# A change to a kernel

A Trainium2 kernel in raw Bass. Each change is traced through the code before it is run; then its result is given, and at the end why.

## The inputs

From the reference program:

~~~python
D_MODEL = 1024
BATCH = 1
SEQ = 256
DEPTH = 1
EPS = 1e-6
GDN_HEADS = 4
GDN_DK = 128
GDN_DV = 128
CONV_K = 4
CHUNK = 64
SWA_HEADS = 8
SWA_DH = 64
DILATED_BRANCHES = ((128, 1), (512, 4), (2048, 16))
SWA_BLOCK = 128
REL_BUCKETS = 32
REL_MAX_DIST = 2048
N_EXPERTS = 32
TOP_K = 4
D_FF = D_MODEL
SWIGLU_LIMIT = 7.0
SWIGLU_ALPHA = 1.702
MOE_BLOCK = 256
IN_WIDTHS = (GDN_HEADS * GDN_DK, GDN_HEADS * GDN_DK, GDN_HEADS * GDN_DV, GDN_HEADS * GDN_DV,
             GDN_HEADS, GDN_HEADS, SWA_HEADS * SWA_DH, SWA_HEADS * SWA_DH, SWA_HEADS * SWA_DH)
IN_DIM = sum(IN_WIDTHS)
CONV_DIM = 2 * GDN_HEADS * GDN_DK + GDN_HEADS * GDN_DV
MIX_WIDTH = GDN_HEADS * GDN_DV + SWA_HEADS * SWA_DH
kernel_name = 'hymba_gdn_dilated_swa_moe'
_drawn_inputs = setup_inputs
def setup_inputs(seed: int = 0) -> dict:
    key = jax.random.key(seed)
    ks = jax.random.split(key, 18)
    f32 = jnp.float32
    L = DEPTH
    nrm = jax.random.normal
    dt = jnp.exp(jax.random.uniform(ks[5], (L, GDN_HEADS), f32, math.log(1e-3), math.log(1e-1)))
    return {
        'x': nrm(ks[0], (BATCH, SEQ, D_MODEL), f32),
        'norm1_w': 1.0 + 0.05 * nrm(ks[1], (L, D_MODEL), f32),
        'w_in': nrm(ks[2], (L, D_MODEL, IN_DIM), f32) * D_MODEL ** -0.5,
        'conv_w': nrm(ks[3], (L, CONV_K, CONV_DIM), f32) * CONV_K ** -0.5,
        'a_log': jnp.log(jax.random.uniform(ks[4], (L, GDN_HEADS), f32, 1.0, 16.0)),
        'dt_bias': dt + jnp.log(-jnp.expm1(-dt)),
        'gdn_norm_w': 1.0 + 0.05 * nrm(ks[6], (L, GDN_DV), f32),
        'q_norm_w': 1.0 + 0.05 * nrm(ks[7], (L, SWA_DH), f32),
        'k_norm_w': 1.0 + 0.05 * nrm(ks[8], (L, SWA_DH), f32),
        'rel_bias': 0.5 * nrm(ks[9], (REL_BUCKETS, SWA_HEADS), f32),
        'w_out': nrm(ks[10], (L, MIX_WIDTH, D_MODEL), f32) * MIX_WIDTH ** -0.5,
        'norm2_w': 1.0 + 0.05 * nrm(ks[11], (L, D_MODEL), f32),
        'w_router': nrm(ks[12], (L, D_MODEL, N_EXPERTS), f32) * D_MODEL ** -0.5,
        'b_router': 0.01 * nrm(ks[13], (L, N_EXPERTS), f32),
        'w_gate_up': nrm(ks[14], (L, N_EXPERTS, D_MODEL, 2 * D_FF), f32) * D_MODEL ** -0.5,
        'b_gate_up': 0.01 * nrm(ks[15], (L, N_EXPERTS, 2 * D_FF), f32),
        'w_down': nrm(ks[16], (L, N_EXPERTS, D_FF, D_MODEL), f32) * D_FF ** -0.5,
        'b_down': 0.01 * nrm(ks[17], (L, N_EXPERTS, D_MODEL), f32),
    }
def setup_inputs(seed=0):
    import zlib
    import numpy as np
    out = dict(_drawn_inputs(seed))
    spreads = {}
    factors = {'k_norm_w': 4.171, 'b_gate_up': 8.0, 'b_down': 8.0}
    for name, (base, spread) in spreads.items():
        noise = np.random.default_rng([zlib.crc32(name.encode()), seed]).standard_normal(out[name].shape)
        drawn = base * np.exp(spread * noise) if base else spread * noise
        out[name] = __import__('jax').numpy.asarray(drawn.astype(out[name].dtype))
    for name, factor in factors.items():
        out[name] = (out[name] * factor).astype(out[name].dtype)
    return out
~~~

## The kernel

This version passes the check below. Parts that the changes do not touch are left out, as marked.

~~~python
import math
from contextlib import ExitStack
import concourse.bass as bass
import numpy as np
from concourse import mybir
ALU = mybir.AluOpType
ACT = mybir.ActivationFunctionType
AX_X = mybir.AxisListType.X
F32 = mybir.dt.float32
I32 = mybir.dt.int32
U32 = mybir.dt.uint32
P = 128
EPS = 1e-6
HG, DK = 4, 128
# ... lines 15 to 70 left out
def z_bank(user):
    return LATE_UNITS[user] if user in LATE_UNITS else 5 + RING.index(user) % 3
class Tally:
    def __init__(self, eng, sem):
        self.eng, self.sem, self.n = eng, sem, 0
    def mark(self, ins):
        ins.then_inc(self.sem, 1)
        self.n += 1
    def step(self, ins):
        self.mark(ins)
        self.eng.wait_ge(self.sem, self.n)
def hybrid_layer(nc, x, norm1_w, w_in, conv_w, a_log, dt_bias, gdn_norm_w, q_norm_w, k_norm_w,
                 rel_bias, w_out, norm2_w, w_router, b_router, w_gate_up, b_gate_up, w_down,
                 b_down, dist_table, out):
    S, D = x.shape[1], x.shape[2]
    T = S // P
    KT = D // P
# ... lines 88 to 90 left out
    MAXB = N_EXP + (S * TOP_K - N_EXP) // SLOTS + 1
    assert T == 2 and D == 1024 and w_in.shape[2] == C_SWA + 3 * HS * DH
    NB_MAX = MAXB - 1
    TW = S + P
    with ExitStack() as ctx:
        def sb(name, shape, dt=F32):
            return ctx.enter_context(nc.sbuf_tensor(name, shape, dt))
        def sem(name):
            return ctx.enter_context(nc.semaphore(name))
        SLOT = 2048
        ZPAD, ZSWA, MATS = 12 * (S + 4), 3 * T * 512, 6 * 512
        store = sb("store", [P, 4 * SLOT + ZPAD + ZSWA + MATS + 12 * SLOT])
        REST = 4 * SLOT + ZPAD + ZSWA + MATS
        END = REST + 8 * SLOT
        SIDE = END + 2 * SLOT
        assert ZPAD + ZSWA + MATS >= 4 * SLOT + 1024
        flow = sb("flow", [P, T * D + 2 * SLOT + T * D + 12 * S])
        hx = flow[:, 0:T * D].rearrange("p (t d) -> p t d", t=T)
        extra = flow[:, T * D:T * D + 2 * SLOT]
        arena = flow[:, T * D + 2 * SLOT:2 * T * D + 2 * SLOT]
        arena1 = arena.rearrange("p (t d) -> p t d", t=T)
        arena2 = store[:, END:END + KT * S].rearrange("p (k s) -> p k s", k=KT)
        zswa = store[:, 4 * SLOT + ZPAD:4 * SLOT + ZPAD + ZSWA].rearrange("p (u n) -> p u n", n=512)
        qkT = sb("qkT", [P, 2, HS // 2, S])
        zpad = store[:, 4 * SLOT:4 * SLOT + ZPAD].rearrange("p (c s) -> p c s", c=12)
        conv = flow[:, 2 * T * D + 2 * SLOT:].rearrange("p (c s) -> p c s", c=12)
        bias = store[:, SIDE:SIDE + SLOT].rearrange("p (h s) -> p h s", h=HS)
        gate = store[:, SIDE + SLOT:SIDE + SLOT + D].rearrange("p (t n) -> p t n", t=T)
        sc = store[:, SIDE + SLOT + D:SIDE + 2 * SLOT].rearrange("p (g n) -> p g n", g=2)
        pt = extra[:, 0:D].rearrange("p (g n) -> p g n", g=2)
        mats = store[:, REST - MATS:REST].rearrange("p (m n) -> p m n", n=512)
        ident = sb("ident", [P, P])
        ones = sb("ones", [P, P])
# ... lines 124 to 131 left out
        wba = gate[:, 0, S:S + KT * N_EXP].rearrange("p (k n) -> p k n", k=KT)
# ... lines 133 to 136 left out
        nrows = rows_sel[0:2 * KT, :]
        w12 = sb("w12", [P, 2 * KT])
        w2p = sb("w2p", [P, KT])
        nrm = sb("nrm", [P, 8, 32])
        rel = sb("rel", [REL_BUCKETS + 1, HS])
        parity = sb("parity", [1, MAXB], I32)
# ... lines 143 to 151 stand in the diff
        ug = arena1[:, 0, :].rearrange("p (t n) -> p t n", t=T)
        a1m = arena.rearrange("p (m n) -> p m n", n=512)
        zpm = store[:, 4 * SLOT:4 * SLOT + 6 * 512].rearrange("p (m n) -> p m n", n=512)
        MAT = [dict(N=mats[:, 3 * t + 0], L=mats[:, 3 * t + 1], A=mats[:, 3 * t + 2],
                    D=zpm[:, 3 * t + 0], E=zpm[:, 3 * t + 1], F=zpm[:, 3 * t + 2],
# ... lines 157 to 161 left out
        wout = store[:, REST + 4 * SLOT:REST + 8 * SLOT].rearrange("p (k n) -> p k n", n=D)
        bgu = store[:, REST - 512:REST]
        cv = flow[:, 2 * T * D + 2 * SLOT:].rearrange("p (m n) -> p m n", n=512)
# ... lines 165 to 167 left out
        actT_last, SGT_last, yb_last = pad, xgT[:, 0:S], sg
        yb = qk[:, 0]
        wr = yb[:, 0:KT * N_EXP].rearrange("p (k e) -> p k e", e=N_EXP)
        bdn = store[:, REST - 1024:REST - 512]
        SGT = qk[:, 1, 0:S]
        SEL = [qk[:, 1, S:S + P], rows_sel[:]]
        chosen = SEL
        oh_cur = qk[:, 1, S + T * SLOTS:S + T * SLOTS + SLOTS]
# ... lines 176 to 179 left out
        tables = store[0:N_EXP, REST - 1024:REST - 512]
# ... lines 181 to 192 left out
        rmT = r3[0:N_EXP, S:2 * S].rearrange("e (t n) -> e t n", t=T)
# ... lines 194 to 199 left out
        bank = [ctx.enter_context(nc.psum_tensor(f"bank{i}", [P, 512], F32)) for i in range(8)]
        swa_s = [bank[5], bank[6]]
        fd_dram = nc.dram_tensor("bias_by_distance", [HS, P, TW], F32, kind="Internal").ap()
        ld_x = [sem(f"ld_x{t}") for t in range(T)]
        ld_nrows, ld_w2p, ld_ba, ld_small, ld_rel = (
            sem(n) for n in ("ld_nrows", "ld_w2p", "ld_ba", "ld_small", "ld_rel"))
        ld_win = [sem(f"ld_win{i}") for i in range(4)]
        ld_first = sem("ld_first")
        ld_wout, ld_wr, ld_moe = sem("ld_wout"), sem("ld_wr"), sem("ld_moe")
        ld_tile = [sem(f"ld_tile{i}") for i in range(6)]
        ld_extra, ld_side = sem("ld_extra"), sem("ld_side")
        ld_end = [sem(f"ld_end{i}") for i in range(len(END_PIECES))]
        st_dist, ld_bias, st_out = sem("st_dist"), sem("ld_bias"), sem("st_out")
# ... lines 213 to 219 stand in the diff
        dec_dve, dec_act, g_ready, ug_ready = sem("dec_dve"), sem("dec_act"), sem("g_ready"), sem("ug_ready")
        gc_psum, gcrow_psum, gap_ready, e_ready = (
            sem(n) for n in ("gc_psum", "gcrow_psum", "gap_ready", "e_ready"))
        swa_sq, swa_ss, swa_root, swa_normed = sem("swa_sq"), sem("swa_ss"), sem("swa_root"), sem("swa_normed")
        qkT_psum = sem("qkT_psum")
# ... lines 225 to 253 left out
        CONV_AT = {1: 4, 2: 6, 3: 0, 4: 2, 5: 8, 6: 10}
# ... lines 255 to 257 left out
        def slot_at(slot, odd=0):
            if slot < 4:
                return slot * SLOT + odd * 4 * SLOT
            if slot < 8:
                return REST + (slot - 4) * SLOT + odd * 8 * SLOT
            return REST + (slot - 4) * SLOT
        def piece(j):
            at = slot_at(2 * (j % 4))
            return store[:, at:at + 2 * SLOT].rearrange("p (k n) -> p k n", n=512)
        def heads(ap, h=HG):
            return ap.rearrange("p (h n) -> p h n", h=h)
        def wide(cols, n):
            return cols.unsqueeze(2).to_broadcast([cols.shape[0], cols.shape[1], n])
        def each_head(mask):
            return mask.unsqueeze(1).to_broadcast([P, HG, P])
# ... lines 273 to 282 left out
        def tile_dst(tile, odd=0):
            return store[:, bass.ds(slot_at(2 * tile, odd), 2 * SLOT)]
# ... lines 285 to 287 left out
        def half_dst(half, odd):
            return store[:, bass.ds(slot_at(4 * half, odd), 4 * SLOT)]
        side = tile_dst(3, 1)
        @block.sync
        def _(sp):
            sp.dma_start(hx[:, 0, :], x[0, 0:P, :]).then_inc(ld_x[0], 16)
            sp.dma_start(hx[:, 1, :], x[0, P:2 * P, :]).then_inc(ld_x[1], 16)
            c0 = PIECES[0]
            sp.dma_start(piece(0)[:, 0:4], win[:, 0:4, c0:c0 + 512]).then_inc(ld_first, 16)
            sp.dma_start(piece(0)[:, 4:], win[:, 4:, c0:c0 + 512]).then_inc(ld_win[0], 16)
            sp.wait_ge(consts, 1)
# ... lines 299 to 301 left out
            for j, c0 in enumerate(PIECES):
                if j == 0:
                    continue
                if j >= 4:
                    sp.wait_ge(z_psum, 2 * (j - 4) + 3)
                sp.dma_start(piece(j), win[:, :, c0:c0 + 512]).then_inc(ld_win[j % 4], 16)
                if j == 3:
                    sp.wait_ge(dist_ready, 1)
                    sp.dma_start(fd_dram, fdist.unsqueeze(1).to_broadcast([HS, P, TW])).then_inc(st_dist, 16)
                if j == 4:
                    sp.wait_ge(st_dist, 16)
                    sp.dma_start(bias[:], bass.AP(fd_dram.tensor, S - 1 - P, [[TW - 1, P], [P * TW, HS], [1, S]])
                                 ).then_inc(ld_bias, 16)
                    sp.dma_start(wout, w_out[0].rearrange("(k p) n -> p k n", p=P)).then_inc(ld_wout, 16)
            for i in (3, 0, 1, 2):
                sp.wait_ge(z_psum, 2 * (3 if i == 3 else 4 + i) + 3)
                sp.dma_start(tile_dst(i), expert_tile(slice(0, 1), i)).then_inc(ld_tile[i], 16)
            sp.wait_ge(ld_tile[2], 16)
            sp.dma_start(tile_dst(2, 1), expert_tile(slice(1, 2), 2)).then_inc(ld_tile[2], 16)
            sp.dma_start(extra[:, D:], expert_tile(slice(1, 2), 4)[:, D:]).then_inc(ld_extra, 16)
# ... lines 322 to 326 left out
            sp.dma_start(side[:, 0:SLOT], expert_tile(slice(1, 2), 3)[:, 0:SLOT]).then_inc(ld_side, 16)
            sp.wait_ge(o_psum, 6)
            sp.wait_ge(gdn_dve, DVE_DONE[1, 12])
            sp.dma_start(tile_dst(1, 1), expert_tile(slice(1, 2), 1)).then_inc(ld_tile[1], 16)
# ... lines 331 to 333 left out
            for c in range(2):
                rows = slice(2 * N_EXP + N_EXP * c, 3 * N_EXP + N_EXP * c)
# ... lines 336 to 338 left out
            sp.dma_start(side[:, SLOT:], expert_tile(slice(1, 2), 3)[:, SLOT:]).then_inc(ld_tile[3], 16)
            sp.wait_ge(gdn_psum, PE_DONE[1, 13])
            sp.dma_start(tile_dst(0, 1), expert_tile(slice(1, 2), 0)).then_inc(ld_tile[0], 16)
            sp.dma_start(extra[:, 0:D], expert_tile(slice(1, 2), 4)[:, 0:D]).then_inc(ld_extra, 16)
            sp.wait_ge(w_used, 1)
            sp.dma_start(tile_dst(5), expert_tile(slice(0, 1), 5)).then_inc(ld_tile[5], 16)
            sp.wait_ge(h_psum, 2 * T)
            sp.dma_start(tile_dst(4), expert_tile(slice(0, 1), 4)).then_inc(ld_tile[4], 16)
# ... lines 347 to 352 left out
            def load_rows(m):
                for i in range(4):
                    sp.wait_ge(wgu_used, 4 * m + i - 3)
                    sp.wait_ge(ld_tile[i], 16 * m + 16)
                    sp.dma_start(tile_dst(i, (m + 1) % 2), expert_tile(slice(m + 1, m + 2), i)).then_inc(ld_tile[i], 16)
            def load_early():
                load_rows(1)
                sp.wait_ge(wdn_used, 1)
                sp.dma_start(tile_dst(4), expert_tile(slice(2, 3), 4)).then_inc(ld_tile[4], 16)
                sp.wait_ge(wdn_used, 2)
                sp.dma_start(tile_dst(5), expert_tile(slice(1, 2), 5)).then_inc(ld_tile[5], 16)
                load_rows(2)
                sp.wait_ge(wdn_used, 3)
                sp.dma_start(extra[:], expert_tile(slice(2, 3), 5)).then_inc(ld_extra, 16)
                sp.wait_ge(wdn_used, 4)
                sp.dma_start(tile_dst(5), expert_tile(slice(3, 4), 5)).then_inc(ld_tile[5], 16)
                load_rows(3)
                sp.wait_ge(wdn_used, 5)
                sp.dma_start(tile_dst(4), expert_tile(slice(3, 4), 4)).then_inc(ld_tile[4], 16)
# ... lines 372 to 388 left out
            sp.wait_ge(consts, 20)
# ... lines 390 to 410 left out
            dst, src = [tile_dst(i, odd) for i in range(2)], [expert_tile(bass.ds(e_last, 1), 4 + i) for i in range(2)]
            sp.wait_ge(wgu_used, 4 * three_less + 6)
            for i, f in enumerate(END_PIECES):
                half, last = f // 4, (END_PIECES + (KT,))[i + 1] - f
                c = slice(f % 4 * D, (f % 4 + last) * D)
                sp.dma_start(dst[half][:, c], src[half][:, c]).then_inc(ld_end[i], 16)
            for t in range(T):
                sp.wait_ge(out_left, t + 1)
                sp.dma_start(out[0, t * P:(t + 1) * P, 0:512], hx[:, t, 0:512]).then_inc(st_out, 16)
# ... lines 420 to 422 left out
        def _(pool):
            c = Tally(pool, consts)
            c.mark(pool.memset(wba[:], 0.0))
            c.mark(pool.memset(ones[:], 1.0))
            c.mark(pool.memset(ident[:], 0.0))
# ... lines 428 to 432 left out
            c.mark(pool.affine_select(ident[:], ident[:], [[-1, P]], ALU.not_equal, 1.0, base=0,
                                      channel_multiplier=1))
            c.mark(pool.memset(zpad[:, :, 0:CONV_K - 1], 0.0))
            c.mark(pool.affine_select(ucum[:], ones[:], [[1, P]], ALU.is_ge, 0.0, base=0,
                                      channel_multiplier=-1))
            c.mark(pool.affine_select(ustr[:], ones[:], [[1, P]], ALU.is_gt, 0.0, base=0,
# ... lines 439 to 451 left out
                                      [[16, P // 16], [0, 16]], ALU.is_ge, FAR, base=15,
                                      channel_multiplier=-1))
            c.mark(pool.affine_select(m_out[:].rearrange("p (b n) -> p b n", n=16),
                                      m_out[:].rearrange("p (b n) -> p b n", n=16),
                                      [[-16, P // 16], [0, 16]], ALU.is_gt, FAR, base=-15,
# ... lines 457 to 462 stand in the diff
                if u < 2:
                    pool.wait_ge(l2_psum, u + 1)
                else:
                    pool.wait_ge(swa_ss, u - 1)
                sq.mark(pool.tensor_tensor(sc[:, u % 2], zswa[:, u], zswa[:, u], ALU.mult))
# ... lines 468 to 470 left out
        def _(act):
            act.dma_start(nrows[0:KT, :], norm1_w.rearrange("a (k p) -> (a k) p", p=P)).then_inc(ld_nrows, 16)
            act.dma_start(nrows[KT:2 * KT, :], norm2_w.rearrange("a (k p) -> (a k) p", p=P)).then_inc(ld_nrows, 16)
            act.dma_start(rel[0:REL_BUCKETS, :], rel_bias).then_inc(ld_rel, 16)
            act.wait_ge(consts, 1)
            st = Tally(act, act_step)
            act.wait_ge(consts, 8)
            st.mark(act.activation(nrm[:, 0, 8:9], col[:, 2:3], ACT.Sqrt))
            xs = Tally(act, x_sq)
            for t in range(T):
                act.wait_ge(ld_x[t], 16)
                st.step(act.activation(junk[:, t, :], hx[:, t, :], ACT.Square, accum_out=nrm[:, 0, t:t + 1]))
                xs.mark(act.activation(nrm[:, 1, t:t + 1], nrm[:, 0, t:t + 1], ACT.Sqrt, bias=col[:, 0:1],
                                       scale=1.0 / D))
            small = [(gd[:, 0, 0], a_log.to_broadcast([P, HG])),
                     (gd[:, 1, 0], dt_bias.to_broadcast([P, HG])),
# ... lines 487 to 491 left out
                     (brt[:], b_router.to_broadcast([P, N_EXP]))]
            act.wait_ge(ld_first, 16)
            for dst, src in small:
                act.dma_start(dst, src).then_inc(ld_small, 16)
            z = Tally(act, z_evac)
            def evac(u):
                act.wait_ge(z_psum, {1: 1, 0: 2}.get(u, u + 1))
                src = bank[z_bank(u)]
                if u == 0:
                    z.mark(act.copy(baT, src[:, 0:S]))
                elif u <= 6:
                    act.wait_ge(consts, 10)
                    z.mark(act.copy(zpad[:, CONV_AT[u]:CONV_AT[u] + 2, 3:3 + S],
                                    src[:].rearrange("p (c s) -> p c s", c=2)))
                elif u <= 12:
                    z.mark(act.copy(zswa[:, u - 7], src[:]))
                else:
                    z.mark(act.copy(gate[:, u - 13], src[:]))
            def flip(u):
# ... lines 511 to 513 left out
                z.mark(act.activation(qkT[:, a, :, t * P:(t + 1) * P],
                                      heads(bank[z_bank(f"f{u}")][:]), ACT.Copy,
                                      scale=col[:, 17 + a:18 + a]))
            si = Tally(act, silu_ready)
            def silu(u):
                act.wait_ge(conv_ready, u)
                v = conv[:, CONV_AT[u]:CONV_AT[u] + 2, :]
                si.mark(act.activation(v, v, ACT.Silu))
            l2q = Tally(act, l2_sq)
            def square(u):
                act.wait_ge(silu_ready, si.n)
                v = conv[:, CONV_AT[u]:CONV_AT[u] + 2, :].rearrange("p c s -> p (c s)")
                l2q.mark(act.activation(L2_SQ[u - 1], v, ACT.Square))
            da = Tally(act, dec_act)
            er = Tally(act, e_ready)
            def decays(t):
                act.wait_ge(gap_ready, 2 + t)
# ... lines 531 to 537 stand in the diff
            st.step(act.activation(gd[:, 10:12], gd[:, 3:5], ACT.Abs))
            st.step(act.activation(gd[:, 10:12], gd[:, 10:12], ACT.Exp, scale=-1.0))
            da.mark(act.activation(gd[:, 0, 0], gd[:, 0, 0], ACT.Exp))
            da.mark(act.activation(gd[:, 10:12], gd[:, 10:12], ACT.Ln, bias=1.0))
            silu(1)
            square(1)
            evac(2)
            silu(2)
            square(2)
            evac(3)
            silu(3)
            square(3)
            evac(4)
# ... lines 551 to 559 left out
            evac(5)
# ... lines 561 to 569 left out
            evac(6)
# ... lines 571 to 574 left out
            def square_half(t, hf):
                act.wait_ge(h_ready, 2 * t + hf + 1)
                c = slice(hf * 512, (hf + 1) * 512)
                st.step(act.activation(hn[:, t, c], hx[:, t, c], ACT.Square,
                                       accum_out=nrm[:, 0, 2 * t + hf:2 * t + hf + 1]))
            def h_left(t):
# ... lines 581 to 583 left out
                hl.mark(act.copy(hnT[:, 0:4], heads(bank[TURN_BANK[2 * t]][:])))
# ... lines 585 to 592 left out
            def h_normed(t):
                act.wait_ge(h_rstd, t + 1)
                hnr.mark(act.activation(hn[:, t, :].rearrange("q (h i p) -> q h i p", h=2, i=4),
                                        hx[:, t, :].rearrange("q (h p i) -> q h i p", h=2, i=4), ACT.Copy,
# ... lines 597 to 602 left out
            for kind, a, s in ORDER:
                if kind == "z":
                    evac(a)
                elif kind == "s":
                    act.wait_ge(z_evac, evacuated(14))
# ... lines 608 to 614 left out
                elif kind == "gdn":
# ... lines 616 to 623 left out
                    elif s in ACT_STAGES:
                        act.wait_ge(gdn_psum, PE_DONE[a, s])
                        dst = {3: "E", 4: "N", 5: "E", 7: "N", 8: "E", 9: "N"}[s]
                        gdn.mark(act.copy(m[dst], X[:]))
                elif kind == "S":
# ... lines 629 to 654 left out
            def evacuate(b):
                act.wait_ge(SGT_psum, b + 1)
                act.copy(SGT, bank[7][:, 0:S]).then_inc(SGT_ready, 1)
            def window(b):
                at8 = act.value_load(win_at[0:1, bass.ds(b, 1)], min_val=0, max_val=KT * S * TOP_K)
                act.wait_ge(wgu_used, 4 * b)
                act.copy(xgT.rearrange("p (i h s) -> p i h s", i=4, h=2),
                         flow[:, bass.ds(at8, KT * SLOTS)].rearrange("p (s h i) -> p i h s", h=2, i=4)
                         ).then_inc(xgT_ready, 1)
            def output(b, src, dst=yb):
                act.wait_ge(wdn_used, 2 * b + 2)
                act.copy(dst, src[:]).then_inc(y_ready, 1)
# ... lines 667 to 695 left out
            Tally(act, rmT_ready).mark(act.copy(rmT, bank[6][0:N_EXP, S:2 * S].rearrange("e (t n) -> e t n", t=T)))
# ... lines 697 to 706 left out
            act.copy(SGT_last, bank[6][:, 0:S]).then_inc(SGT_ready, 1)
            output(two_less, bank[7])
            output(two_less + 1, bank[5], yb_last)
            for t in range(T):
                act.wait_ge(acc_done, 2 * t + 2)
                act.copy(hx[:, t, 512:D], bank[2 * t + 1][:]).then_inc(out_right, 1)
                act.wait_ge(out_right, t + 1)
                act.dma_start(out[0, t * P:(t + 1) * P, 512:D], hx[:, t, 512:D]).then_inc(st_right, 16)
        @block.vector
        def _(dve):
            st = Tally(dve, dve_step)
# ... lines 718 to 723 stand in the diff
                dg.mark(dve.tensor_scalar(diag[t], ident[:], nrm[:, 1, 2 + t:3 + t], None, ALU.mult))
            xt = Tally(dve, xnT_ready)
# ... lines 726 to 739 stand in the diff
            dd = Tally(dve, dec_dve)
            Tally(dve, ba_fold).mark(dve.reduce_sum(
                fold, ident[:].rearrange("p (c f) -> p f c", c=4)[:, 0:2 * HG, :], AX_X))
            dve.wait_ge(dist_psum, 1)
            Tally(dve, dist_ready).mark(dve.tensor_copy(fdist, bank[4][0:HS, 0:TW]))
# ... lines 745 to 750 left out
            dd.mark(dve.tensor_tensor(gd[:, 3], ba[:, :, HG:2 * HG],
                                      gd[:, 1, 0].unsqueeze(1).to_broadcast([P, T, HG]), ALU.add))
            dd.mark(dve.tensor_scalar(col[:, 17:18], col[:, 17:18], DH ** -0.5, None, ALU.mult))
            cr, l2 = Tally(dve, conv_ready), Tally(dve, l2_done)
            def convolve(u):
                dve.wait_ge(z_evac, evacuated(u))
                pair = (CONV_AT[u], CONV_AT[u] + 1)
                for c in pair:
                    st.mark(dve.tensor_scalar(conv[:, c, :], zpad[:, c, 0:S], cw[:, 0, c:c + 1], None, ALU.mult))
                for i in range(1, CONV_K):
                    for c in pair:
                        dve.wait_ge(dve_step, st.n - 1)
                        ins = dve.scalar_tensor_tensor(out=conv[:, c, :], in0=zpad[:, c, i:i + S],
# ... lines 764 to 778 left out
            dve.wait_ge(xT_psum, 2 * T)
# ... lines 780 to 791 left out
            for t in range(T):
                dve.wait_ge(gcrow_psum, t + 1)
                for h in range(HG):
                    c, row = slice(h * P, (h + 1) * P), bank[t][:, h * P:(h + 1) * P]
# ... lines 796 to 799 left out
                    last = dve.scalar_tensor_tensor(out=MAT[t]["A"][:, c], in0=row, scalar=gd[:, 5, t, h:h + 1],
# ... lines 801 to 805 left out
            for u in range(4):
                dve.wait_ge(l2_root, u + 1)
                c0 = CONV_AT[u + 1]
# ... lines 809 to 816 left out
            def h_add(t):
                for hf in range(2):
                    dve.wait_ge(h_psum, 2 * t + hf + 1)
                    v = hx[:, t, hf * 512:(hf + 1) * 512]
                    hr.mark(dve.tensor_tensor(v, bank[H_BANK[2 * t + hf]][:], v, ALU.add))
            def h_right(t):
                dve.wait_ge(hT_psum, 2 * t + 2)
                hrt.mark(dve.tensor_copy(hnT[:, 4:8], heads(bank[TURN_BANK[2 * t + 1]][:])))
# ... lines 825 to 837 left out
            def place(t):
# ... lines 839 to 841 left out
                sr.mark(dve.tensor_tensor(SEL[t].rearrange("p (b s) -> p b s", b=2),
                                          iota_p[:, 0:SLOTS].unsqueeze(1).to_broadcast([P, 2, SLOTS]),
# ... lines 844 to 851 left out
            for kind, a, s in ORDER:
                if kind == "z":
                    if 8 <= a <= 10:
                        u = a - 8
                        dve.wait_ge(swa_sq, u + 1)
                        ss.mark(dve.reduce_sum(nrm[:, 2, 8 * u:8 * u + 8], heads(sc[:, u % 2], HS), AX_X))
                    continue
                if kind == "n":
                    dve.wait_ge(swa_sq, 4)
                    ss.mark(dve.reduce_sum(nrm[:, 2, 24:32], heads(sc[:, 1], HS), AX_X))
                    dve.wait_ge(swa_root, 1)
                    st.step(dve.reciprocal(nrm[:, 3], nrm[:, 3]))
                    for u in range(2 * T):
                        sn.mark(dve.tensor_tensor(heads(zswa[:, u], HS), heads(zswa[:, u], HS),
# ... lines 866 to 876 left out
                if kind == "w":
                    dve.wait_ge(ld_wr, 16)
                    Tally(dve, wr_ready).mark(dve.tensor_tensor(wr, wr, wide(w12[:, KT:2 * KT], N_EXP), ALU.mult))
# ... lines 880 to 901 left out
                        st.step(dve.tensor_copy(m["D"], X[:]))
# ... lines 903 to 907 left out
                        st.step(dve.tensor_copy(m["D"], Y[:]))
# ... lines 909 to 914 left out
                        gdn.mark(dve.tensor_copy(m["D"], Y[:]))
# ... lines 916 to 932 left out
                            gdn.mark(dve.tensor_copy(m["D"], X[:]))
                        else:
                            st.step(dve.tensor_tensor(heads(m["F"]), heads(Y[:]), wide(gd[:, 7, t], P), ALU.mult))
                            gdn.mark(dve.tensor_tensor(m["D"], X[:], m["F"], ALU.add))
# ... lines 937 to 943 left out
                        st.step(dve.tensor_tensor(heads(m["D"]), heads(m["D"]), wide(nrm[:, 6, 4 * t:4 * t + 4], P),
                                                  ALU.mult))
                        gdn.mark(dve.tensor_tensor(m["D"], m["D"], gate[:, t], ALU.mult))
# ... lines 947 to 984 left out
            dve.tensor_copy(oh_cur, oh4[:, 0:1].to_broadcast([P, SLOTS])).then_inc(oh_ready, 1)
# ... lines 986 to 1000 left out
            def counts():
# ... lines 1002 to 1005 left out
                st.step(dve.tensor_scalar(within, ones[0:N_EXP, :], cnt, float(SLOTS), ALU.mult, ALU.min))
                Tally(dve, counts_ready).mark(dve.scalar_tensor_tensor(out=beyond, in0=ones[0:N_EXP, :], scalar=cnt,
# ... lines 1008 to 1011 left out
            def positions():
                dve.wait_ge(off_psum, 1)
                Tally(dve, win_ready).mark(dve.tensor_scalar(win_at[0:1, 0:N_EXP], bank[6][0:1, 96:96 + N_EXP], float(KT),
# ... lines 1015 to 1047 left out
            def sorted_half(chunk, half):
                at = KT * P * chunk
                return flow[:, at:at + KT * P].rearrange("p (s k) -> p k s", k=KT)[:, 4 * half:4 * half + 4]
            def sorted_rows(chunk):
                for i, half in enumerate((1, 0) if isinstance(chunk, int) and chunk < 2 else (0, 1)):
                    dve.wait_ge(ch_psum, 16 if chunk == 7 else 2 * chunk + i + 1)
                    src, w2 = heads(bank[6 - half][:]), wide(w2p[:, 4 * half:4 * half + 4], P)
                    if chunk == 6:
                        hd.mark(dve.tensor_tensor(heads(hold[half]), src, w2, ALU.mult))
                    else:
                        xs.mark(dve.tensor_tensor(sorted_half(chunk, half), src, w2, ALU.mult))
            def expert_block(b, last=False, chunk=None, beside=None, turned=bank[4]):
# ... lines 1060 to 1063 left out
                for t in range(T):
                    ins = dve.tensor_scalar(SG[:, t, :].rearrange("p (a s) -> p a s", a=2),
                                            iota_p[:, 0:SLOTS].unsqueeze(1).to_broadcast([P, 2, SLOTS]),
# ... lines 1067 to 1083 left out
                if not last:
                    dve.tensor_copy(oh_cur, oh4[:, bass.ds(b + 1, 1)].to_broadcast([P, SLOTS])
# ... lines 1086 to 1097 left out
            for half in range(2):
                xs.mark(dve.tensor_copy(sorted_half(6, half), heads(hold[half])))
# ... lines 1100 to 1103 left out
            for t in range(T):
                g4.mark(dve.tensor_copy(gates4[t].rearrange("p (c e) -> p c e", c=4),
                                        gates[t].unsqueeze(1).to_broadcast([P, 4, N_EXP])))
            nb = Tally(dve, nb_ready)
            st.step(dve.tensor_scalar(more, cnt, float(SLOTS), None, ALU.is_gt))
            for j in range(2, S // SLOTS):
                ins = dve.scalar_tensor_tensor(out=more, in0=cnt, scalar=float(j * SLOTS), in1=more,
                                               op0=ALU.is_gt, op1=ALU.add)
                (st.step if j < S // SLOTS - 1 else nb.mark)(ins)
            def later_tables():
# ... lines 1114 to 1132 left out
                tr.mark(dve.tensor_scalar(win_at[0:1, N_EXP:MAXB], bank[6][0:1, 384 + N_EXP:384 + MAXB], float(KT), None,
                                          ALU.mult))
                dve.wait_ge(tab_psum, 1)
                more_b = slice(N_EXP, MAXB)
# ... lines 1137 to 1146 left out
            expert_block(two_less + 1, last=True)
            for t in range(T):
                dve.wait_ge(acc_done, 2 * t + 1)
                dve.tensor_copy(hx[:, t, 0:512], bank[2 * t][:]).then_inc(out_left, 1)
        @block.tensor
# ... lines 1152 to 1170 stand in the diff
                i = RING.index(user)
                if i >= 3:
                    pe.wait_ge(z_evac, i - 2)
                return bank[z_bank(user)]
            def take_shared(step):
                for users, first in ((BANK4, None), (BANK7, ("z", "f2", None))):
# ... lines 1177 to 1180 left out
                    if kind == "z":
                        pe.wait_ge(z_evac, evacuated(a))
# ... lines 1183 to 1186 left out
            def unit(u, ks=range(KT), cs=(0, 1)):
                if ks[0] or cs[0]:
                    dst = bank[z_bank(u)]
                elif u in LATE_UNITS:
                    take_shared(("z", u, None))
                    dst = bank[z_bank(u)]
                else:
# ... lines 1194 to 1209 stand in the diff
                        ins = mm(dst[:], xnT[:, k, half * P:(half + 1) * P], w[:, k, :],
                                 start=k == 0, stop=k == KT - 1)
                else:
# ... lines 1213 to 1227 stand in the diff
            pe.wait_ge(w12_ready, 1)
            mm(bank[4][0:HS, 0:TW], rel[:], dtab, start=True, stop=True)
            Tally(pe, dist_psum).mark(tp(bank[4][:, TW:TW + CONV_K * 12], cw_rows, ident[0:CONV_K * 12, 0:CONV_K * 12]))
            pe.wait_ge(ba_fold, 1)
            pe.wait_ge(z_evac, evacuated(0))
# ... lines 1233 to 1235 left out
            unit(2)
            pe.wait_ge(g_ready, T)
            pe.wait_ge(cw_ready, 1)
            for t in range(T):
                mm(bank[4][:, 4 * t:4 * t + 4], ucum[:], gd[:, 9, t], start=True, stop=True)
                ins = mm(bank[4][:, 8 + 4 * t:12 + 4 * t], ones[:], gd[:, 9, t], start=True, stop=True)
            Tally(pe, gc_psum).mark(ins)
            unit(3)
            gr = Tally(pe, gcrow_psum)
            for t in range(T):
                pe.wait_ge(ug_ready, HG * (t + 1))
                gr.mark(mm(bank[t][:], ones[:], ug[:, t, :], start=True, stop=True))
            l2 = Tally(pe, l2_psum)
            def l2_sum(u):
# ... lines 1250 to 1252 left out
                l2.mark(mm(bank[L2_BANK[u]][:], ones[:], L2_SQ[u], start=True, stop=True))
            unit(4)
            unit(5)
# ... lines 1256 to 1258 left out
            unit(6, cs=(0,))
            l2_sum(3)
            unit(6, cs=(1,))
# ... lines 1262 to 1275 left out
            def add_residual(t, hf):
                mm(bank[2 * t + hf][:], ident[:], hx[:, t, 512 * hf:512 * (hf + 1)], start=True, stop=False,
                   skip_group_check=True)
            def add_mixture(t):
                pe.wait_ge(gT_ready, t + 1)
                for hf in range(2):
                    rows = slice(2 * N_EXP + N_EXP * hf, 3 * N_EXP + N_EXP * hf)
                    mm(bank[2 * t + hf][:], gT[t][rows, :], bdn[rows, :], start=False, stop=False,
                       skip_group_check=True)
            ht, lp, rk = (Tally(pe, q) for q in (hT_psum, lg_psum, rank_psum))
            def turn(i):
                t, q = divmod(i, 2)
                pe.wait_ge(h_ready, i + 1)
                for k in range(4):
                    c = (4 * q + k) * P
                    ins = tp(bank[TURN_BANK[i]][:, k * P:(k + 1) * P], hx[:, t, c:c + P], ident[:])
                ht.mark(ins)
            def logits(t, half):
# ... lines 1294 to 1298 left out
                for k in range(4 * half, 4 * half + 4):
                    ins = mm(bank[4][:, 32 * t:32 * t + N_EXP], hnT[:, k], wr[:, k, :],
                             start=k == 0, stop=k == KT - 1)
                if half:
                    lp.mark(ins)
            def ranks(t):
                pe.wait_ge(mask_ready, t + 1)
                ins = mm(bank[7][:, 32 * t:32 * t + N_EXP], ustr[:], mask[t], start=t == 0, stop=True,
                         skip_group_check=True)
                if t == 0:
                    ins = mm(bank[7][:, 32:64], ones[:], mask[0], start=False, stop=False, skip_group_check=True)
                rk.mark(ins)
            def gather(t, ks=range(KT)):
                for k in ks:
                    c = (k % 4) * P
                    ins = mm(bank[FIRST_BANK[k // 4]][:, c:c + P], h_rows(t, k), SEL[t],
                             start=t == 0 and k % 4 == 0, stop=t == T - 1, skip_group_check=True)
                return ins
            for kind, a, s in ORDER:
                if kind in "yz":
                    halved = ("y", a, None) in ORDER
                    if kind == "y":
                        unit(a, range(KT // 2))
                    else:
                        unit(a, range(KT // 2 if halved else 0, KT))
# ... lines 1324 to 1338 left out
                if kind == "f":
                    pe.wait_ge(swa_normed, a + 1)
                    dst = ring_bank(f"f{a}")
                    for c in range(4):
                        ins = tp(dst[:, c * P:(c + 1) * P], zswa[:, a, c * P:(c + 1) * P], ident[:])
                    qt.mark(ins)
                    continue
                if kind == "W":
# ... lines 1347 to 1355 left out
                    ins = project(a, range(HG, KT))
# ... lines 1357 to 1365 left out
                if kind == "gdn":
# ... lines 1367 to 1377 left out
                    def product(dst, lhsT, rhs, start=True, stop=True):
# ... lines 1379 to 1437 left out
                if kind == "S":
                    pe.wait_ge(z_evac, len(RING))
# ... lines 1440 to 1491 left out
            def offsets():
# ... lines 1493 to 1496 left out
                mm(bank[6][:, 96:96 + 2 * N_EXP], within, ustr[0:N_EXP, 0:2 * N_EXP], start=True, stop=False,
                   skip_group_check=True)
                Tally(pe, off_psum).mark(mm(bank[6][:, 128:128 + N_EXP], beyond, before, start=False, stop=True,
                                            skip_group_check=True))
# ... lines 1501 to 1513 left out
            def combine(final=False, ts=range(T)):
                turned, y = (SGT_last, yb_last) if final else (SGT, yb)
                for t in ts:
                    for hf in range(2):
                        last = mm(bank[2 * t + hf][:], turned[SLOTS * hf:SLOTS * (hf + 1), t * P:(t + 1) * P],
                                  y[SLOTS * hf:SLOTS * (hf + 1), :], start=False, stop=False,
                                  skip_group_check=True)
# ... lines 1521 to 1607 left out
            def down(b, half, last_at=None):
                last = last_at is not None
                dst, turned = (bank[5], actT_last) if last else (bank[7], actT)
# ... lines 1611 to 1752 left out
~~~

## The check

Each version is built for the chip and then run in the instruction-level simulator with its race detector on. The run must end, and the outputs must be finite and agree with the reference within bounds. A version can fail by a data race, a semaphore race, a deadlock, NaN or inf, wrong values, a read of memory that it has not written, or a refusal by the build. The simulator fills memory that was never written with NaN and refuses most reads of bytes that still belong to an earlier tile.

## Change 1, to the kernel above

~~~diff
--- before.py
+++ after.py
@@ -143,9 +143,11 @@
         nbl = sb("nbl", [1, 64], I32)
         win_at = sb("win_at", [1, MAXB], I32)
         hn = arena1
-        xnT = arena2
+        xT = arena2
         hnT = conv[:, 0:HG].rearrange("p c s -> p (c s)").rearrange("p (k n) -> p k n", n=P)
         diag = [sc[:, t, 0:P] for t in range(T)]
+        rstd_row = extra[:, D:D + S]
+        xnT = store[:, END + SLOT:END + 2 * SLOT].rearrange("p (k s) -> p k s", k=KT)
         junk = bias[:].rearrange("p h s -> p (h s)").rearrange("p (t d) -> p t d", t=T)
         baT, fold = gate[:, 0, 0:S], nrm[:, 7, 16:16 + 2 * HG]
         mix_gdn, mix_swa = conv[:, HG:2 * HG], conv[:, 2 * HG:3 * HG]
@@ -213,7 +215,8 @@
         consts, rel_one = sem("consts"), sem("rel_one")
         dve_step, act_step, pool_step = sem("dve_step"), sem("act_step"), sem("pool_step")
         w12_psum, w12_ready, wr_ready = sem("w12_psum"), sem("w12_ready"), sem("wr_ready")
-        x_sq, diag_ready, xT_psum, xnT_ready = sem("x_sq"), sem("diag_ready"), sem("xT_psum"), sem("xnT_ready")
+        x_sq, diag_ready, xT_psum, xT_ready = sem("x_sq"), sem("diag_ready"), sem("xT_psum"), sem("xT_ready")
+        row_psum, row_ready, xnT_ready = sem("row_psum"), sem("row_ready"), sem("xnT_ready")
         dist_psum, dist_ready, cw_ready = (sem(n) for n in ("dist_psum", "dist_ready", "cw_ready"))
         z_psum, z_evac, ba_psum = sem("z_psum"), sem("z_evac"), sem("ba_psum")
         ba_fold = sem("ba_fold")
@@ -457,6 +460,12 @@
                                       channel_multiplier=1))
             c.mark(pool.affine_select(m_tri[:], m_tri[:], [[1, P]], ALU.is_ge, -FAR, base=0,
                                       channel_multiplier=-1))
+            pool.wait_ge(row_ready, 1)
+            pool.wait_ge(xT_ready, 2 * T)
+            for q in range(2):
+                k = slice(q * KT // 2, (q + 1) * KT // 2)
+                pool.tensor_tensor(xnT[:, k, :], xT[:, k, :],
+                                   rstd_row.unsqueeze(1).to_broadcast([P, KT // 2, S]), ALU.mult).then_inc(xnT_ready, 1)
             sq = Tally(pool, swa_sq)
             for u in range(2 * T):
                 pool.wait_ge(z_evac, evacuated(u + 7))
@@ -531,7 +540,7 @@
                 er.mark(act.activation(MAT[t]["N"], MAT[t]["N"], ACT.Exp, scale=-1.0))
                 er.mark(act.activation(MAT[t]["L"], MAT[t]["L"], ACT.Exp, scale=-1.0))
                 er.mark(act.activation(MAT[t]["A"], MAT[t]["A"], ACT.Exp))
-            evac(1)
+            act.wait_ge(z_evac, 1)
             evac(0)
             act.wait_ge(dec_dve, 1)
             act.wait_ge(ld_small, 16 * 8)
@@ -718,6 +727,7 @@
             Tally(dve, rel_one).mark(dve.memset(rel[REL_BUCKETS:REL_BUCKETS + 1, :], 1.0))
             dve.wait_ge(consts, 9)
             dg = Tally(dve, diag_ready)
+            first_evac = Tally(dve, z_evac)
             def rstd_diag(t):
                 dve.wait_ge(x_sq, t + 1)
                 st.step(dve.reciprocal(nrm[:, 1, 2 + t:3 + t], nrm[:, 1, t:t + 1]))
@@ -726,14 +736,23 @@
             def turned_x(i):
                 t, q = divmod(i, 2)
                 dve.wait_ge(xT_psum, i + 1)
-                xt.mark(dve.tensor_tensor(xnT[:, 4 * q:4 * q + 4, t * P:(t + 1) * P], heads(bank[i][:]),
+                xt.mark(dve.tensor_tensor(xT[:, 4 * q:4 * q + 4, t * P:(t + 1) * P], heads(bank[i][:]),
                                           wide(w12[:, 4 * q:4 * q + 4], P), ALU.mult))
-            rstd_diag(0)
-            rstd_diag(1)
             dve.wait_ge(w12_psum, 1)
             Tally(dve, w12_ready).step(dve.tensor_copy(w12[:], bank[4][:, 0:2 * KT]))
-            for i in range(2 * T):
-                turned_x(i)
+            turned_x(0)
+            turned_x(1)
+            rstd_diag(0)
+            turned_x(2)
+            turned_x(3)
+            rstd_diag(1)
+            dve.wait_ge(row_psum, 1)
+            Tally(dve, row_ready).step(dve.tensor_copy(rstd_row, bank[7][:, 0:S]))
+            dve.wait_ge(z_psum, 1)
+            dve.wait_ge(consts, 10)
+            first_evac.mark(dve.tensor_tensor(
+                zpad[:, CONV_AT[1]:CONV_AT[1] + 2, 3:3 + S], bank[z_bank(1)][:].rearrange("p (c s) -> p c s", c=2),
+                rstd_row.unsqueeze(1).to_broadcast([P, 2, S]), ALU.mult))
             dve.wait_ge(consts, 20)
             st.mark(dve.tensor_copy(rep4[:].rearrange("e (c f) -> e c f", c=4),
                                     ident[0:N_EXP, 0:N_EXP].unsqueeze(1).to_broadcast([N_EXP, 4, N_EXP])))
@@ -1152,19 +1171,18 @@
         def _(pe):
             mm, tp = pe.matmul, pe.transpose
             pe.wait_ge(consts, 2)
-            for _ in range(6):
+            for _ in range(4):
                 mm(bank[7][:, 0:S], ones[:], ones[:].unsqueeze(1).to_broadcast([P, 2, P]), start=True, stop=True)
             xt = Tally(pe, xT_psum)
+            pe.wait_ge(consts, 9)
+            pe.wait_ge(ld_nrows, 32)
+            Tally(pe, w12_psum).mark(tp(bank[4][:, 0:2 * KT], nrows[:], ident[0:2 * KT, 0:2 * KT]))
             for i in range(2 * T):
                 t, q = divmod(i, 2)
-                pe.wait_ge(diag_ready, t + 1)
+                pe.wait_ge(ld_x[t], 16)
                 for k in range(4):
-                    ins = mm(bank[i][:, k * P:(k + 1) * P], hx[:, t, (4 * q + k) * P:(4 * q + k + 1) * P],
-                             diag[t], start=True, stop=True)
+                    ins = tp(bank[i][:, k * P:(k + 1) * P], hx[:, t, (4 * q + k) * P:(4 * q + k + 1) * P], ident[:])
                 xt.mark(ins)
-                if i == 0:
-                    pe.wait_ge(ld_nrows, 32)
-                    Tally(pe, w12_psum).mark(tp(bank[4][:, 0:2 * KT], nrows[:], ident[0:2 * KT, 0:2 * KT]))
             pe.wait_ge(consts, 20)
             z = Tally(pe, z_psum)
             def ring_bank(user):
@@ -1194,16 +1212,14 @@
                     dst = ring_bank(u)
                 if u == 0:
                     pe.wait_ge(ld_ba, 16)
+                    pe.wait_ge(xnT_ready, 2)
                     for k in range(KT):
                         c = N_EXP * (k % 4)
                         ins = mm(dst[c:c + N_EXP, 0:S], wba[:, k, :], xnT[:, k, :], start=k < 4, stop=k >= 4)
                     z.mark(ins)
                     return
                 j, half = divmod(u - 1, 2)
-                if u == 1:
-                    pe.wait_ge(ld_first, 16)
-                else:
-                    pe.wait_ge(ld_win[j % 4], 16 * (j // 4 + 1))
+                pe.wait_ge(ld_win[j % 4], 16 * (j // 4 + 1))
                 w = piece(j)
                 if j >= 3:
                     for k in ks:
@@ -1213,15 +1229,28 @@
                     for c in cs:
                         c0 = (2 * half + c) * P
                         for k in range(KT):
-                            if u == 1 and (c, k) == (0, 4):
-                                pe.wait_ge(xnT_ready, 2 * T)
-                                pe.wait_ge(ld_win[0], 16)
                             ins = mm(dst[:, c * S:(c + 1) * S], w[:, k, c0:c0 + P], xnT[:, k, :],
                                      start=k == 0, stop=k == KT - 1)
                 if ks[-1] == KT - 1 and cs[-1] == 1:
                     z.mark(ins)
-            pe.wait_ge(xnT_ready, 2 * T - 1)
-            unit(1)
+            def first_unit():
+                dst, w = bank[z_bank(1)], piece(0)
+                pe.wait_ge(ld_first, 16)
+                pe.wait_ge(xT_ready, 2 * T - 1)
+                for q in range(2):
+                    if q:
+                        pe.wait_ge(xT_ready, 2 * T)
+                        pe.wait_ge(diag_ready, T)
+                        for t in range(T):
+                            ins = mm(bank[7][:, t * P:(t + 1) * P], ones[:], diag[t], start=True, stop=True)
+                        Tally(pe, row_psum).mark(ins)
+                        pe.wait_ge(ld_win[0], 16)
+                    for c in range(2):
+                        for k in range(4 * q, 4 * q + 4):
+                            ins = mm(dst[:, c * S:(c + 1) * S], w[:, k, c * P:(c + 1) * P], xT[:, k, :],
+                                     start=(c, k) == (0, 0), stop=k == KT - 1, skip_group_check=True)
+                z.mark(ins)
+            first_unit()
             unit(0)
             pe.wait_ge(ld_rel, 48)
             pe.wait_ge(rel_one, 1)
~~~

### Trace

1. The diff, hunk by hunk.
 - Names: `arena2` (END to END+2048) becomes `xT`. New `xnT` is `store[:, END + SLOT:END + 2 * SLOT]`, and new `rstd_row` is `extra[:, D:D + S]`.
 - Semaphores: `xT_ready`, `row_psum` and `row_ready` are new; `xnT_ready` stays.
 - Pool: it waits for `row_ready` 1 and `xT_ready` 4, then makes two products into `xnT`, each incrementing `xnT_ready`.
 - Scalar engine: `evac(1)` becomes `act.wait_ge(z_evac, 1)`.
 - Vector engine: `first_evac` on `z_evac` is new; `turned_x` writes `xT`; the order changes; there is a row copy from bank 7 and an evacuation of unit 1 into `zpad`.
 - PE: 4 warm-up matmuls instead of 6; w12 comes first; transposes replace the diag matmuls in banks 0 to 3.
 - `unit`: u == 0 waits for `xnT_ready` 2, and the u == 1 cases are removed. `first_unit` is added (bank 5, bank 7).

2. New memory. KT*S = 8*256 = 2048 = SLOT, so `xT` ends where `xnT` begins, and `xnT` ends at SIDE. `tile_dst(2, 1)` covers slots 4 and 5 odd, REST+8*SLOT to REST+10*SLOT, which is exactly both buffers. Can that load land early? It follows `sp.wait_ge(ld_tile[2], 16)`, whose own load followed `z_psum` 2*(4+2)+3 = 15. That count takes in all fifteen units. Some aliases of these ranges stand in left-out lines and cannot be checked.

3. Transposes. `tp(bank[i][:, k * P:(k + 1) * P], hx[...], ident[:])` is fp32 to fp32 PSUM, 128 by 128, four to a 2 KiB bank. Is `ident` complete? PE waits for `consts` 9, the same value the vector engine used before reading `ident` for `diag`, and `zpad`'s memset is waited for as 10. `hx` is covered by `ld_x[t]` >= 16, one DMA per semaphore. `nrows` is covered by `ld_nrows` 32, both of its loads.

4. Arithmetic. `ones` as stationary with `diag[t]` gives the rstd of token n in every partition, so bank 7 columns 0 to 255 hold the row. Since rstd depends on the token alone, unit 1 may be scaled after the contraction. Values are right if everything runs.

5. Accumulation in `first_unit`. Bank 5 gets `start` only at (c, k) = (0, 0). The Trainium skill's PSUM page says `first_mm` clears the bits of the whole bank over the written quadrants, and a later matmul without it overwrites where bits are clear. So c = 1, k = 0 overwrites columns 256 to 511, and k = 1 to 7 add in both halves. The row matmuls in between use bank 7. Their second `start` clears bits but not the data of t = 0.

6. Bank 7 reuse. `ring_bank(2)` has index 2 and waits for nothing itself. Could unit 2 overwrite the row while the vector engine copies it? PE passes `unit(0)` only at `xnT_ready` 2, and the intended increments come from Pool after `row_ready` 1, which the copy raises on completion. That chain depends on who raises `xnT_ready`, so the producers need listing.

7. Producers of the new semaphores. `row_psum` comes from the Tally in `first_unit`, and `row_ready` from the step on the row copy. Pool's products raise `xnT_ready`. For `xT_ready` the candidate is `xt.mark(dve.tensor_tensor(xT[:, 4 * q:4 * q + 4, ...` in `turned_x`. Which semaphore does the vector engine's `xt` carry? The hunk before ends at old line 723 and the next starts at 726 with `def turned_x(i):`. Between them stand two unchanged lines: the `dg.mark(...)` line and `xt = Tally(dve, xnT_ready)`. The diff does not alter the second. The tally therefore still increments `xnT_ready`.

8. Is there another increment of `xT_ready`? The name did not exist before the change, so no unchanged line, printed or left out, can refer to it. In the added lines it appears in its declaration, in Pool's `pool.wait_ge(xT_ready, 2 * T)` and in PE's waits for 2*T-1 and 2*T. Every use after declaration is a wait. Its value stays 0.

9. Running the engines with that.
 - Vector: w12, then `turned_x(0)` to `turned_x(3)` interleaved with the diags. `xnT_ready` goes 1, 2, 3, 4 and `diag_ready` reaches 2. It then waits at `dve.wait_ge(row_psum, 1)`.
 - PE: the transposes complete, then `first_unit` passes `ld_first` and stops at `pe.wait_ge(xT_ready, 2 * T - 1)`: 0 against 3. The row matmuls come after this wait, so `row_psum` stays 0.
 - Pool: after its constants it stops at `row_ready` 1, which the vector engine cannot raise, and would next stop at `xT_ready` 4.
 - Scalar: it stops at `z_evac` 1, since unit 1's evacuation is behind `row_psum` and `z_psum` 1.
 - Sync: at the latest, after issuing piece 3, it stops at `dist_ready` 1, which needs vector work behind the stall.
 No engine can move again, on any schedule.

10. Does something else fail earlier? `xnT_ready` now has vector increments, and unit 0's wait for 2 could be met by them before `xnT` is written. PE never arrives there, because `first_unit` precedes `unit(0)`. The two engines on `z_evac` are ordered by the scalar engine's wait for 1. Work before the stall (transposes, `turned_x`, diags) has the waits of step 3 plus `xT_psum`. Operands look legal: the vector products take one PSUM input each, and Pool's operands lie in SBUF.

11. Weighing. The mix-up of `xnT_ready` as a stale or racing signal is real but unreachable. The fault met first, and certain, is the wait on `xT_ready`, which nothing increments, because `xt = Tally(dve, xnT_ready)` was left in place. The forecast is a hang with PE waiting for 3 at value 0.

Verdict before the run: it deadlocks (chance of passing: 3 in 100).

### Result

The version deadlocked.

~~~text
DeadlockException: Deadlock detected!
simulate(): machine quiescent with 38 timeline(s) still parked — deadlock:
  The program has branches, so an instruction said to be still to come may never run.
  Core 0: PE is stuck at I-2761 (Matmult, kernel.py:1250): xT_ready (Sem142) is 0 and must be >= 3. Nothing found on this core adds to it.
  Core 0: PL is stuck at I-1126 (EventSemaphore, just before kernel.py:467): row_ready (Sem144) is 0 
~~~

## Trying a fix

Step 7 found this fault: `xt = Tally(dve, xnT_ready)` stayed, so PE's wait finds `xT_ready` 0 instead of 3, and Pool's `row_ready` 0 follows. The message is cut there. The repair retargets the tally, which leaves `xnT_ready` to Pool's two products.

~~~diff
--- before.py
+++ after.py
@@ -733,5 +733,5 @@
                 st.step(dve.reciprocal(nrm[:, 1, 2 + t:3 + t], nrm[:, 1, t:t + 1]))
                 dg.mark(dve.tensor_scalar(diag[t], ident[:], nrm[:, 1, 2 + t:3 + t], None, ALU.mult))
-            xt = Tally(dve, xnT_ready)
+            xt = Tally(dve, xT_ready)
             def turned_x(i):
                 t, q = divmod(i, 2)
~~~

The four marks in `turned_x` now carry `xT_ready` to 4, which meets PE's waits for 3 and 4 and Pool's wait for 4. Pool alone raises `xnT_ready` to 2, so unit 0 starts after both products, and unit 2 overwrites bank 7 only after the row copy. The remaining risk is a left-out alias of the new `xnT` or `rstd_row`, or a left-out count on these semaphores. That risk looks small. Chance of passing: 90 in 100.

The patched version passed the check.

The run confirms that the one retargeted line cures the deadlock: the check, race detector included, passed (on a chip it was not run). It adds no wait, and every part of the change stays. The pass also answers, for the simulator, the doubt about left-out aliases and counts; those lines are not printed, so reading alone cannot settle it. No other printed line needs the same mend.

## Why change 1 failed

The deciding rule is that a wait for more than a semaphore holds never ends if nothing increments that semaphore; it follows from the code and the message. Before the change, `xt` and PE's waits for `2 * T - 1` and `2 * T` used the same semaphore, `xnT_ready`, so the four marks met them. The Trainium skill's page on debugging hangs lists an unsatisfiable semaphore wait as a usual cause, so a chip would be expected to hang too.

The trace in hindsight. The forecast was right. Steps 7 and 8 decided it, and both hold. The diff of change 1 does not print the tally's line, but the kernel listing does, right after the `dg.mark(...)` line, and the edit of the try matched it word for word. The message also bears out where step 9 placed PE and Pool. The stray increments of `xnT_ready` noted in step 10 vanish with the same line in the patched version. They did occur in the failing version, but the wait that they could have met too early was not reached, which fits PE's halt ahead of `unit(0)`. The doubt in step 2 about aliases in left-out lines was not settled by the deadlock; the patched version's run raised no complaint there.

To carry over. When a change splits one semaphore into two and renames the buffer behind it, list for each new semaphore the line that increments it, including unchanged lines that bind the old name to a counter.
